# A change to a kernel

A Trainium2 kernel in raw Bass. Each change is traced through the code before it is run; then its result is given, and at the end why.

## The inputs

From the reference program:

~~~python
D_MODEL = 2048
BATCH = 1
SEQ = 128
DEPTH = 2
DEC_BATCH = 1
DEC_SEQ = 256
PAST_LEN = 128
GRID_W = 64
EXPAND = 2
E_MIX = EXPAND * D_MODEL
E_A = E_MIX // 2
E_B = E_MIX - E_A
HEAD_DIM = 128
N_HEADS_A = E_A // HEAD_DIM
NA_ROWS = 8
NA_COLS = 16
NA_QB = 16
NA_KS = NA_QB + NA_COLS
SHORT_CONV = 3
E_C = E_MIX
CONF_CONV = 31
N_EVEN = (DEPTH + 1) // 2
N_ODD = DEPTH // 2
ALPHA = (2.0 * DEPTH) ** 0.25
BETA = (8.0 * DEPTH) ** -0.25
LN_EPS = 1e-5
NEG_BIG = -1e30
kernel_name = "hybrid_natten_shortconv_conformer_dit_step"
_drawn_inputs = setup_inputs
def setup_inputs(seed: int = 0) -> dict:
    key = jax.random.key(seed)
    ks = jax.random.split(key, 24)
    f32 = jnp.float32
    nrm = lambda k, s: jax.random.normal(k, s, f32)
    return {
        "x_prompt": nrm(ks[0], (BATCH, SEQ, D_MODEL)),
        "x_sample": nrm(ks[1], (DEC_BATCH, DEC_SEQ, D_MODEL)),
        "cache_k": nrm(ks[2], (DEC_BATCH, N_EVEN, PAST_LEN, N_HEADS_A, HEAD_DIM)),
        "cache_v": nrm(ks[3], (DEC_BATCH, N_EVEN, PAST_LEN, N_HEADS_A, HEAD_DIM)),
        "c": nrm(ks[4], (DEC_BATCH, D_MODEL)),
        "c_ctx": nrm(ks[5], (D_MODEL,)),
        "w_ada": nrm(ks[6], (DEPTH, D_MODEL, 3 * D_MODEL)) * D_MODEL ** -0.5,
        "b_ada": nrm(ks[7], (DEPTH, 3 * D_MODEL)) * 0.01,
        "ln_g": 1.0 + 0.01 * nrm(ks[8], (DEPTH, D_MODEL)),
        "ln_b": 0.01 * nrm(ks[9], (DEPTH, D_MODEL)),
        "w_in_even": nrm(ks[10], (N_EVEN, D_MODEL, 4 * E_A + 4 * E_B)) * D_MODEL ** -0.5,
        "conv_short_w": nrm(ks[11], (N_EVEN, SHORT_CONV, E_B)) * SHORT_CONV ** -0.5,
        "rpb": 0.02 * nrm(ks[12], (N_EVEN, N_HEADS_A, 2 * NA_ROWS - 1, 2 * NA_COLS - 1)),
        "w_out_even": nrm(ks[13], (N_EVEN, E_MIX, D_MODEL)) * (E_MIX ** -0.5) * BETA,
        "w_in_odd": nrm(ks[14], (N_ODD, D_MODEL, 3 * E_C)) * D_MODEL ** -0.5,
        "conv_conf_w": nrm(ks[15], (N_ODD, CONF_CONV, E_C)) * CONF_CONV ** -0.5,
        "conv_conf_b": 0.01 * nrm(ks[16], (N_ODD, E_C)),
        "ln_conf_g": 1.0 + 0.01 * nrm(ks[17], (N_ODD, E_C)),
        "ln_conf_b": 0.01 * nrm(ks[18], (N_ODD, E_C)),
        "w_out_odd": nrm(ks[19], (N_ODD, E_C, D_MODEL)) * (E_C ** -0.5) * BETA,
    }
def setup_inputs(seed=0):
    import zlib
    import numpy as np
    out = dict(_drawn_inputs(seed))
    spreads = {}
    factors = {'cache_k': 4.48,
     'cache_v': 4.059,
     'b_ada': 5.251,
     'ln_g': 12.908,
     'ln_b': 12.911,
     'rpb': 200.0,
     'conv_conf_b': 23.292,
     'ln_conf_g': 200.0,
     'ln_conf_b': 200.0}
    for name, (base, spread) in spreads.items():
        noise = np.random.default_rng([zlib.crc32(name.encode()), seed]).standard_normal(out[name].shape)
        drawn = base * np.exp(spread * noise) if base else spread * noise
        out[name] = __import__('jax').numpy.asarray(drawn.astype(out[name].dtype))
    for name, factor in factors.items():
        out[name] = (out[name] * factor).astype(out[name].dtype)
    return out
~~~

## The kernel

This version passes the check below. Parts that the changes do not touch are left out, as marked.

~~~python
from contextlib import ExitStack
import concourse.bass as bass
from concourse import mybir
ALU = mybir.AluOpType
ACT = mybir.ActivationFunctionType
AX_X = mybir.AxisListType.X
F32 = mybir.dt.float32
F32R = mybir.dt.float32r
ds = bass.ds
P = 128
D = 2048
KD = D // P
TC, TL = 128, 256
T = TC + TL
E_MIX = 4096
KE = E_MIX // P
HEADS = 16
# ... lines 18 to 38 left out
class Phase:
    def __init__(self, before, bodies, order, first=0):
# ... lines 41 to 63 left out
    def used(self, i, s):
        return self.w(i, self.weights.index((s, self.parts - 1))) + 1 + RING
# ... lines 66 to 95 left out
EVEN = Phase(FIRST, HEADS, _order, first=1)
TOP_FREE = EVEN.w(HEADS - 1, 2 * 7 - 1) + 1 + RING
# ... lines 98 to 102 left out
LATE_CHUNK = HEADS - 1
# ... lines 104 to 120 left out
        _order += _strips([("g", _gate)], [(0, 0), (0, 1)])
        _gate += 1
ODD_TAIL = len(_order)
while _gate < KE - 4:
    _order += _strips([("g", _gate)], [(0, 0), (0, 1)])
    _gate += 1
_order += _strips([("g", _gate + n) for n in range(4)], [(n, q) for q in range(2) for n in range(4)])
ODD = Phase(OUT0, 1, _order)
ODD_STRIP = {name: s for s, name in enumerate(ODD_STRIPS)}
ODD_LAST = [ODD.weights.index((s, 1)) for s in range(ODD.nstrips)]
PAIRS_ODD = ODD.nw // 2
NORM_FROM = ODD_TAIL // 2 + 5
NORM = {NORM_FROM + n: range(4 * n, 4 * n + 4) for n in range(KE // 4)}
SPLIT = {PAIRS_ODD - 2 + n: range(4 * n, 4 * n + 4) for n in range(KE // 4)}
def odd_ready(n):
# ... lines 136 to 141 stand in the diff
           (2, 4): [("b", 0)], (2, 6): [("g", 2)], (3, 1): [("gate", 3)], (3, 3): [("g", 3)]}
B_BANKS, SHIFT_BANKS = (5, 6, 0), (4, 7, 4)
BY_TILE = OUT1.nw - RING
BY_DVE = (2, 2, 3)
EVEN_SECTIONS = [2, 1, 0, 3, 5, 6, 4, 7]
V_, K_, Q_, GA_, CG_, XIN_, BG_, GB_ = range(8)
ADDED = {}
for _t in range(KD):
    _body, _pair = (1, 3 + _t) if _t < 4 else (_t // 4 + 1, 1 + _t % 4) if _t < KD - 4 else (3, 6 + (_t > KD - 4))
    ADDED.setdefault((_body, _pair), []).append(_t)
POOLED = KD - 1
CALLS = (POOLED, KE - 2)
BEFORE = (0, KD)
CLEARED = (1, 2 + POOLED)
class Steps:
# ... lines 157 to 168 left out
def program(nc, xT, w_ada, w_in_even, w_out_even, w_in_odd, w_out_odd, params, ln_rows, conf_w, rpb,
            cache_k, cache_v, mask, ident, y, new_k, new_v):
    ctx = ExitStack()
    with ctx:
        sb = lambda name, shape, dt=F32: nc.alloc_sbuf_tensor(name, [P] + shape, dt)
        sem = lambda name: ctx.enter_context(nc.semaphore(name))
# ... lines 175 to 181 left out
        h_hi = placed("h_hi", [KD, T], F32R, at)
        h_lo = placed("h_lo", [KD, T], F32R, at + KD * T * 4)
# ... lines 184 to 200 left out
        mod_next = sb("mod_next", [2, KD, 2])
# ... lines 202 to 206 left out
        full = [placed(f"full{e}", [T], F32, at + e * T * 4) for e in range(2)]
# ... lines 208 to 234 left out
        kT, qT = (scratch(n, [TC]) for n in ("kT", "qT"))
# ... lines 236 to 242 left out
        bias = scratch("bias", [2, TL])
# ... lines 244 to 248 left out
        PADW = T + 3 * HALO
        up = [scratch(f"up{e}", [PADW]) for e in range(2)]
# ... lines 251 to 266 left out
        bank = [nc.alloc_psum_tensor(f"bank{b}", [P, 512], F32) for b in range(8)]
# ... lines 268 to 271 left out
        made = [bank[b][:, 0:T] for b in (B_V, B_MISC, 3)]
        skew = nc.dram_tensor("skew", (HEADS, N_DR, GRID_W, SKEW_W), F32, kind="Internal").ap()
        gates = nc.dram_tensor("gates", (KE, P, T), F32, kind="Internal").ap()
        gate_line = nc.dram_tensor("gate_line", (2, D), F32, kind="Internal").ap()
        window = skew.rearrange("h r q c -> h r (q c)")[:, :, GRID_W - 1:GRID_W - 1 + GRID_W * (SKEW_W - 1)]\
            .rearrange("h r (q c) -> h q r c", q=GRID_W)[:, :, :, 0:GRID_W]
        def slot_of(ph, k):
            return FIRST_SLOTS[k] if ph is FIRST and k < FIRST.nw else ph.w(0, k) % RING
        def strip_of(ph, s):
            return bank[{CG_: B_V, XIN_: B_MISC}[s]] if ph is FIRST and s in (CG_, XIN_) else STRIP[s % RING]
        def tile_chunk(i, n):
            return x[:, 4 * i:4 * i + 4, n * P:(n + 1) * P]
        def result(n, i):
            if not n:
                return tile_chunk(i, n)
            m = (n - 1) * OUT1.bodies + i
            return raw_flat[m // 2][:, m % 2 * WIDE:(m % 2 + 1) * WIDE].rearrange("p (a b) -> p a b", b=P)
        def pooled(n, i):
# ... lines 290 to 295 stand in the diff
        raw_landed = [sem(f"raw_landed{s}") for s in range(RING)]
        slots_found = sem("slots_found")
        map_landed = [sem(f"map_landed{m}") for m in range(MAP_RING)]
        map_used = sem("map_used")
        hi_ready = sem("hi_ready")
        lo_ready = [sem("lo_ready_even"), sem("lo_ready_odd")]
        slab_used = sem("slab_used")
        ada_used = sem("ada_used")
        bank_free = [sem(f"bank_free{s}") for s in range(RING)]
        x_landed = [sem(f"x_landed{j}") for j in range(GROUPS)]
        eye_landed, params_landed = sem("eye_landed"), sem("params_landed")
        cond_cleared = sem("cond_cleared")
        conf_w_landed = sem("conf_w_landed")
        cond_ready = sem("cond_ready")
        rows_out, turned, mod_ready = sem("rows_out"), sem("turned"), sem("mod_ready")
        gates_stored, gates_landed = [sem(f"gates_stored{e}") for e in range(2)], [sem(f"gates_landed{e}") for e in range(4)]
        consts_ready = sem("consts_ready")
        dve_step = sem("dve_step")
        full_ready, top_ready = sem("full_ready"), sem("top_ready")
        h_ready = sem("h_ready")
# ... lines 316 to 326 left out
        gate_known, gate_stored, b_row_landed = (sem(n) for n in ("gate_known", "gate_stored", "b_row_landed"))
        gate_rows_landed = [sem(f"gate_rows_landed{i}") for i in range(OUT1.bodies)]
        g_row_landed = [sem(f"g_row_landed{i}") for i in range(OUT1.bodies)]
        tile_done, tile_gated, chunk_ready, chunk_counted, chunk_weighted = (
            sem(n) for n in ("tile_done", "tile_gated", "chunk_ready", "chunk_counted", "chunk_weighted"))
        var_known, deviation_known, shift_known, shifted, scaled_out = (
            sem(n) for n in ("var_known", "deviation_known", "shift_known", "shifted", "scaled_out"))
        b_kept = sem("b_kept")
        applied, weighted_last, applied_last = (sem(n) for n in ("applied", "weighted_last", "applied_last"))
        eps_ready, rstd_tile_ready = sem("eps_ready"), sem("rstd_tile_ready")
        kv_stored, kt_free, y_stored = sem("kv_stored"), sem("kt_free"), sem("y_stored")
        osplit_top, osplit_ready = sem("osplit_top"), sem("osplit_ready")
        z_added, z_ready, x_scaled, total_ready = (sem(n) for n in ("z_added", "z_ready", "x_scaled", "total_ready"))
        pool_centered = sem("pool_centered")
        mean_done, centered, squared, square_used, scaled, x_ready = (
# ... lines 342 to 348 stand in the diff
        un_ready, us_ready, mixed_ready = (sem(n) for n in ("un_ready", "us_ready", "mixed_ready"))
        def evicted(eng, ph, i, s):
            b, value = ph.bank(i, s)
            eng.wait_ge(bank_free[b], value + 1)
        def low_half(eng, ph, i, k):
            slot, _ = ph.raw(i, "w", k)
            mine = slot_of(ph, k)
            eng.wait_ge(hi_ready, ph.w(i, k) + 1)
            eng.tensor_tensor(w_lo[mine][:], raw[slot][:], w_hi[mine][:].bitcast(F32), ALU.subtract)\
               .then_inc(lo_ready[k % 2], 1)
        block = ctx.enter_context(nc.Block())
        @block.sync
        def _(sp):
            sp.dma_start(par[:], params).then_inc(params_landed, 16)
            sp.dma_start(eyes[:], ident).then_inc(eye_landed, 16)
# ... lines 364 to 411 left out
            for i in range(ODD.bodies):
                for r, (_, s, _) in enumerate(ODD.order):
                    kind, c = ODD_STRIPS[s]
                    load(ODD, i, r, slab_of(ODD, r, w_in_odd, c + "abg".index(kind) * KE))
# ... lines 416 to 418 left out
            for n in range(TILES):
                for i in range(OUT1.bodies):
                    if i < BY_DVE[n]:
                        sp.wait_ge(applied, sum(BY_DVE[:n]) + i + 1)
# ... lines 423 to 427 left out
            sp.wait_ge(kv_stored, 32 * HEADS)
        @block.tensor
        def _(pe):
# ... lines 431 to 453 left out
            def map_slots(j, q):
                if q == 0 and j:
                    pe.wait_ge(rows_out, j)
                first = MAPS.index((j, q))
# ... lines 458 to 474 left out
            def ahead(k, t0, t1):
                slab(FIRST, 0, k, h_hi, h_lo, (h_ready, 0), t0, t1)
# ... lines 477 to 490 left out
            pe.wait_ge(h_ready, KD)
# ... lines 492 to 498 left out
            def even_head(i, first):
                def strip(s):
                    k = EVEN.weights.index((s, 0))
                    slab(EVEN, i, k, h_hi, h_lo)
                    slab(EVEN, i, k + 1, h_hi, h_lo)
                if first:
                    slab(FIRST, 0, 2 * BG_, h_hi, h_lo, None, 0, SLAB_K // 2)
                    evicted(pe, FIRST, 0, CG_)
                else:
                    for k in range(8):
                        slab(EVEN, i, k, h_hi, h_lo)
# ... lines 510 to 512 left out
                if first:
                    slab(FIRST, 0, 2 * BG_, h_hi, h_lo, None, SLAB_K // 2, SLAB_K)
# ... lines 515 to 526 left out
                for k in range(2 * BG_ + first, 2 * BG_ + 3):
                    slab(EVEN, i, k, h_hi, h_lo)
                slab(EVEN, i, 2 * BG_ + 3, h_hi, h_lo)
                pe.wait_ge(pt_ready, i + 1)
                pe.wait_ge(vk_ready, i + 1)
                pe.matmul(bank[B_V][:, 0:TC], vk[:, 0, :], probT[:, 6, :], start=True, stop=True)
                for j, v in enumerate((vk[:, 1, :], vk[:, 2, :], cv[:])):
                    mm = pe.matmul(bank[B_V][:, TC:T].rearrange("p (a b) -> p a b", a=2), v, probT[:, j:j + 4:3, :],
# ... lines 535 to 633 left out
            def ahead(k, t):
                slab(ODD, 0, k, h_hi, h_lo, (h_ready, KD) if k in (0, 3) else None, t, t + 1)
            HIGH_FIRST = 3
            for t in range(HIGH_FIRST):
                pe.wait_ge(top_ready, KD + t + 1)
                for k in range(3):
                    if not t:
                        odd, ready = ODD.low(0, k)
                        pe.wait_ge(bank_free[ODD.bank(0, k)[0]], ODD.bank(0, k)[1])
                        pe.wait_ge(lo_ready[odd], ready)
                    slot, out = ODD.w(0, k) % RING, STRIP[ODD.bank(0, k)[0]][:, 0:T]
                    pe.matmul(out, w_hi[slot][:, t, :], h_hi[:, t, :], start=(t == 0), stop=False)
                    pe.matmul(out, w_lo[slot][:, t, :], h_hi[:, t, :], start=False, stop=False)
                pe.wait_ge(h_ready, KD + t + 1)
                for k in range(3):
                    slot, out = ODD.w(0, k) % RING, STRIP[ODD.bank(0, k)[0]][:, 0:T]
                    pe.matmul(out, w_hi[slot][:, t, :], h_lo[:, t, :], start=False, stop=False)
            for k, t in RAMP[3 * HIGH_FIRST:]:
                ahead(k, t)
            for k in range(6, ODD.nw):
                slab(ODD, 0, k, h_hi, h_lo)
# ... lines 655 to 669 left out
        def _(act):
            act.sem_inc(slab_used, RING)
            def split_high(ph, i, pair):
                for k in (2 * pair, 2 * pair + 1):
                    high_half(ph, i, k)
            def high_half(ph, i, k):
# ... lines 676 to 682 left out
                act.activation(w_hi[mine][:], raw[slot][:], ACT.Copy).then_inc(hi_ready, 1)
# ... lines 684 to 688 left out
            for t in range(KD):
                act.wait_ge(full_ready, t + 1)
                act.activation(h_hi[:, t, :], full[t % 2][:], ACT.Copy).then_inc(top_ready, 1)
# ... lines 692 to 696 left out
            def even_head(i, first):
# ... lines 698 to 701 left out
                def split_out(s, context, high, done):
                    act.wait_ge(slab_used, ph.used(i, s))
                    act.activation(context[:], strip_of(ph, s)[:, 0:TC], ACT.Copy)
                    act.activation(high[:, 0:TL], strip_of(ph, s)[:, TC:T], ACT.Copy).then_inc(done, 1)
                if first:
                    high_half(FIRST, 0, 12)
                else:
                    last_gate(i - 1)
                    split_high(EVEN, i, 1)
                    split_high(EVEN, i, 2)
                    split_high(EVEN, i, 3)
                act.wait_ge(kt_free, i + 1)
                split_out(K_, kT, k_hi, k_top)
                if not first:
                    split_high(EVEN, i, 4)
                split_out(Q_, qT, q_hi, q_top)
                act.wait_ge(cache_landed, 32 * i + 32)
                act.activation(k_hi[:, TL:TL + P], kcT[:], ACT.Copy).then_inc(cache_top, 1)
# ... lines 720 to 722 left out
                if not first:
                    split_high(EVEN, i, 5)
                strip_out(CG_, o[:, ds(i + HEADS, 1), :], ACT.Copy)
                if first:
                    split_high(FIRST, 0, 7)
                if not first:
                    split_high(EVEN, i, 6)
                    split_high(EVEN, i, 7)
                act.wait_ge(max_ready, i + 1)
                for n, (a, b) in enumerate(((0, 3), (3, 6), (6, 7))):
                    p = prob[:, a * P:b * P]
                    act.activation(p, p, ACT.Exp, bias=stat[:, 0, n:n + 1],
                                   accum_out=stat[:, 1, n:n + 1]).then_inc(exp_ready, 1)
                act.wait_ge(recip_ready, i + 1)
                for n, (a, b) in enumerate(((0, 3), (3, 6), (6, 7))):
                    p = prob[:, a * P:b * P]
                    ins = act.activation(p, p, ACT.Copy, scale=stat[:, 3, n:n + 1])
                ins.then_inc(p_ready, 1)
                split_high(FIRST if first else EVEN, i, 8)
# ... lines 742 to 745 left out
            act.wait_ge(head_done, HEADS // 2 + 1)
            for k in range(4):
                act.activation(o_hi[:, k, :], o[:, k, :], ACT.Copy).then_inc(osplit_top, 1)
            for k in range(4, SLAB_K):
                act.activation(o_hi[:, k, :], o[:, k, :], ACT.Copy).then_inc(osplit_top, 1)
            last_gate(HEADS - 1)
            act.wait_ge(head_done, HEADS)
            for k in range(SLAB_K, HEADS - 1):
                act.activation(o_hi[:, k, :], o[:, k, :], ACT.Copy).then_inc(osplit_top, 1)
            def out_projection(ph):
                def advance(k):
                    if k == HEADS - 1:
                        act.wait_ge(head_done, HEADS + 1)
                    act.activation(o_hi[:, k, :], o[:, k, :], ACT.Copy).then_inc(osplit_top, 1)
                for i in range(ph.bodies):
                    for pair in range(8):
                        split_high(ph, i, pair + 1)
                        if i == 0:
                            for k in TOP_STEPS.get(pair, ()):
                                advance(k)
                        for t in ADDED.get((i, pair), ()):
# ... lines 767 to 772 stand in the diff
                    if not n:
                        act.wait_ge(rstd_ready, 2)
                        act.wait_ge(gate_stored, 32)
                    act.dma_start(gate_rows[:, :, part_n], gate_line[:, part_n].rearrange("(o c) d -> o c d", o=1)
                                  .partition_broadcast(P)).then_inc(gate_rows_landed[n], 16)
                elif row == "g":
                    if not n:
                        for e in range(2):
                            act.wait_ge(gates_stored[e], 16 * (KE // 2 + 1))
                    act.dma_start(g_row[:, part_n], ln_rows[0:1, part_n].partition_broadcast(P)).then_inc(g_row_landed[n], 16)
                else:
                    act.wait_ge(mixed_ready, KE)
                    act.dma_start(b_row[:], ln_rows[1:2, :].partition_broadcast(P)).then_inc(b_row_landed, 16)
            def tile_projection():
                for i in range(OUT1.bodies):
                    for pair in range(8):
# ... lines 789 to 791 left out
                        if not (i == OUT1.bodies - 1 and pair == 7):
                            split_high(OUT1, i, pair + 1)
# ... lines 794 to 799 left out
                for n in range(TILES):
                    act.wait_ge(var_known, n + 1)
                    act.activation(deviation[:, n:n + 1], tile_mean_var[:, n, 1:2], ACT.Sqrt, bias=eps[:])\
                       .then_inc(deviation_known, 1)
                    act.wait_ge(shift_known, n + 1)
                    for i in range(BY_DVE[n], OUT1.bodies):
                        chunk = tile_chunk(i, n)
                        act.activation(chunk, chunk, ACT.Identity, bias=shift_tile[:, n:n + 1],
                                       scale=rstd_tile[:, n:n + 1]).then_inc(scaled_out, 1)
            def square_of(call, t, src, ready, count):
                act.wait_ge(ready, count + t + 1)
                if BEFORE[call] + t >= 2:
                    act.wait_ge(square_used, BEFORE[call] + t - 1)
                act.activation(square[t % 2][:], src[:, t, :], ACT.Square).then_inc(squared, 1)
            def root(call, to, inverse):
                act.wait_ge(inv_var_ready, call + 1)
                act.activation(to, inverse, ACT.Sqrt).then_inc(rstd_ready, 1)
            def affine(layer, t):
                g, b = (par_of(n)[:, layer * KD + t:layer * KD + t + 1] for n in ("ln_g", "ln_b"))
# ... lines 819 to 831 stand in the diff
                act.sem_inc(gates_stored[e], 16)
            def gate_out(s, c):
                act.wait_ge(slab_used, ODD.used(0, s))
                act.wait_ge(gates_stored[c % 2], 16 * (c // 2 + 1))
                b, _ = ODD.bank(0, s)
                act.activation(sg[c % 2][:], STRIP[b][:, 0:T], ACT.Silu).then_inc(bank_free[b], 1)
                evicted(act, ODD, 0, s)
                act.dma_start(gates[c], sg[c % 2][:]).then_inc(gates_stored[c % 2], 16)
            def sigmoid_out(s, c):
                act.wait_ge(slab_used, ODD.used(0, s))
                if c >= 2:
                    evicted(act, ODD, 0, ODD_STRIP["a", c - 2])
                b, _ = ODD.bank(0, s)
                act.activation(sig[c % 2][:], STRIP[b][:, 0:T], ACT.Sigmoid).then_inc(bank_free[b], 1)
            def gate_in(k):
# ... lines 847 to 850 left out
            def odd_step(n):
                for k in SPLIT.get(n, ()):
                    act.wait_ge(mixed_ready, k + 1)
                    if k == 0:
                        act.wait_ge(slab_used, ODD.w(0, ODD.nw - 5) + 1 + RING)
                    if k == KD // 2:
                        act.wait_ge(slab_used, OUT1.w0 + RING)
                    act.activation(o_hi[:, k, :], o[:, k, :], ACT.Copy).then_inc(osplit_top, 1)
                for k in NORM.get(n, ()):
                    g, b = (par_of(name)[:, k:k + 1] for name in ("conf_g", "conf_lb"))
                    act.wait_ge(un_ready, k + 1)
                    act.activation(o[:, k, :], o[:, k, :], ACT.Silu, bias=b, scale=g).then_inc(us_ready, 1)
                    if 4 <= k + 2 < KE:
                        gate_in(k + 2)
            for n in range(PAIRS_ODD):
# ... lines 866 to 870 left out
                if n > 1:
                    split_high(ODD, 0, n + 1)
                if 3 <= n < KD + 3:
                    affine(0, n - 3)
                if 5 <= n < KD + 5:
                    act.wait_ge(x_tiles_ready, n - 4)
                    act.activation(x[:, n - 5, :], bank[B_S0][:, 0:T], ACT.Copy, scale=ALPHA).then_inc(x_turned, 1)
                if n == KD + 5:
                    act.wait_ge(gate_spread, 1)
                    act.activation(gate_turned[:], bank[B_S0][:, 0:P], ACT.Copy).then_inc(gate_copied, 1)
# ... lines 881 to 902 left out
        def _(dve):
            steps = Steps()
            def step(ins):
                ins.then_inc(dve_step, 1)
                dve.wait_ge(dve_step, steps.passed())
            def alternate(ins, chains=2, starts=False):
                ins.then_inc(dve_step, 1)
                passed = steps.passed()
                if not starts:
                    dve.wait_ge(dve_step, passed - (chains - 1))
            def split_low(ph, i, pair):
                low_half(dve, ph, i, 2 * pair)
            def modulate(layer, t):
                if t >= 2:
                    dve.wait_ge(h_ready, layer * KD + t - 1)
                for c, (a, b) in enumerate(((0, TC), (TC, T))):
                    ins = dve.tensor_scalar(full[t % 2][:, a:b], x[:, t, a:b],
                                            mod[:, 3 * layer + 1, t, c:c + 1], mod[:, 3 * layer, t, c:c + 1],
                                            ALU.mult, ALU.add)
                ins.then_inc(full_ready, 1)
            def input_low(layer, t):
# ... lines 924 to 931 stand in the diff
                bb = par_of("b_ada")[:, a * KD:b * KD].rearrange("p (s t c) -> p s t c", t=KD, c=1)\
                    .to_broadcast([P, b - a, KD, 2])
                for s in range(a, b):
                    bs = par_of("b_ada")[:, s * KD:(s + 1) * KD].rearrange("p (t c) -> p t c", c=1)\
                        .to_broadcast([P, KD, 2])
                    step(dve.tensor_tensor(mod[:, s, :, :], mod[:, s, :, :], bs, ALU.add))
                for s in range(a, b):
                    if s % 3 == 1:
                        step(dve.tensor_scalar(mod[:, s, :, :], mod[:, s, :, :], 1.0, None, ALU.add))
            dve.memset(ones[:], 1.0).then_inc(consts_ready, 1)
            dve.wait_ge(params_landed, 16)
            def row_out(j):
                if j >= 2:
                    dve.wait_ge(turned, j - 1)
                dve.wait_ge(map_used, PARTS * (j + 1))
                dve.tensor_copy(rows[:, j % 2, :], bank[B_S1][:, 0:CHUNK]).then_inc(rows_out, 1)
            def finish(j):
                dve.wait_ge(turned, j + 1)
                for a in range(2):
# ... lines 951 to 953 left out
                    ins = dve.scalar_tensor_tensor(mod[:, a, 2 * j:2 * j + 2, :], got, float(a), bb, ALU.add, ALU.add)
# ... lines 955 to 961 left out
            step(dve.memset(cx[:], 0.0))
            mod_flat = mod[:].rearrange("p s t c -> p (s t c)")
            def even_head(i, first, folded_before):
# ... lines 965 to 969 left out
                def map_ahead():
# ... lines 971 to 973 left out
                    for t in range(2):
                        for c in range(2):
# ... lines 976 to 979 left out
                            else:
                                ins = dve.scalar_tensor_tensor(to, w, by, to, ALU.mult, ALU.add)
# ... lines 982 to 1014 left out
                mix = o[:, ds(i + HEADS, 1), :].rearrange("p a b -> p (a b)")
# ... lines 1016 to 1018 left out
                dve.tensor_tensor(cx[:, 1:1 + TC], xin[:, 0:TC], mix[:, 0:TC], ALU.mult)
                ins = dve.tensor_tensor(cx[:, 2 + TC:2 + T], xin[:, TC:T], mix[:, TC:T], ALU.mult)
# ... lines 1021 to 1024 left out
                for qt, b in ((0, B_S0), (1, B_S1)):
                    at0 = qt * 3 * P
                    dve.scalar_tensor_tensor(prob[:, at0:at0 + TL], bank[b][:, 0:TL], SCALE, bias[:, qt, :],
                                             ALU.mult, ALU.add)
                    dve.tensor_scalar(prob[:, at0 + TL:at0 + 3 * P], bank[b][:, TL:3 * P], SCALE, None, ALU.mult)
                step(dve.tensor_scalar(prob[:, 6 * P:7 * P], bank[B_MISC][:, 0:P], SCALE, None, ALU.mult))
                dve.tensor_reduce(stat[:, 2, 0:2], prob[:, 0:6 * P].rearrange("p (a b) -> p a b", a=2), AX_X, ALU.max)
                step(dve.tensor_reduce(stat[:, 2, 2:3], prob[:, 6 * P:7 * P], AX_X, ALU.max))
# ... lines 1033 to 1036 left out
                for tap in range(3):
                    wt = par_of("short_w")[:, ds(i + tap * KD, 1)]
                    for a, b, z in ((0, TC, 0), (TC, T, 1)):
# ... lines 1040 to 1042 left out
                        else:
                            ins = dve.scalar_tensor_tensor(dst, src, wt, dst, ALU.mult, ALU.add)
                    step(ins)
                turn_probabilities(i)
                dve.wait_ge(slab_used, EVEN.used(i, BG_))
                ins = dve.tensor_tensor(mix, mix, STRIP[BG_ % RING][:, 0:T], ALU.mult)
# ... lines 1049 to 1051 left out
            def low_out(i, s, high, low, done):
                dve.wait_ge(done, i + 1)
                dve.tensor_tensor(low[:, 0:TL], STRIP[s % RING][:, TC:T], high[:, 0:TL].bitcast(F32), ALU.subtract)\
# ... lines 1055 to 1069 left out
            def head_out(i):
                mix = o[:, ds(i + HEADS, 1), :].rearrange("p a b -> p (a b)")
                evicted(dve, EVEN, i, GB_)
                step(dve.tensor_tensor(mix, mix, sgb[:], ALU.mult))
# ... lines 1074 to 1084 left out
            def turn_folded(i):
# ... lines 1086 to 1088 left out
                dve.tensor_reduce(fold_sum[0:32, :], folded[0:32, :].rearrange("p (a b) -> p a b", b=32), AX_X, ALU.add)\
# ... lines 1090 to 1103 left out
            def split_mixed(layer, k):
                dve.wait_ge(osplit_top, layer * KE + k + 1)
# ... lines 1106 to 1109 left out
            head_out(HEADS - 1)
            def odd_step(n):
                def scale(k):
                    dve.wait_ge(mean_taken, k + 1)
                    dve.tensor_tensor(o[:, k, :], o[:, k, :], rstd_bank, ALU.mult).then_inc(un_ready, 1)
                for k in NORM.get(n, ()):
                    dve.tensor_tensor(o[:, k, :], o[:, k, :], mean_bank, ALU.subtract).then_inc(mean_taken, 1)
                    if k % 4:
                        scale(k - 1)
                    if k % 4 == 3:
                        scale(k)
                for k in SPLIT.get(n, ()):
                    split_mixed(1, k)
            def out_projection(ph):
                def body(i, first):
                    for pair in range(8):
                        if 1 <= pair < 5:
                            late_product(i, pair - 1)
                        split_low(ph, i, pair + 1)
                        if first:
                            for k in LOW_STEPS.get(pair, ()):
                                split_mixed(0, k)
                            if pair == 0:
                                turn_folded(HEADS - 1)
# ... lines 1134 to 1139 stand in the diff
                            next_modulation()
                        if i == 1 and pair == 2:
                            dve.wait_ge(pivot_ready, 1)
                            step(dve.tensor_scalar(bank[B_S0][:, 0:T], bank[B_S1][:, 0:T], 1.0 / P, None, ALU.mult))
                            for t in range(4):
                                dve.wait_ge(z_added, t + 1)
                                dve.tensor_tensor(x[:, t, :], x[:, t, :], bank[B_S0][:, 0:T], ALU.subtract)\
                                   .then_inc(z_ready, 1)
                        if i == 1 and pair in (3, 4, 5):
                            for t in range(4 * pair - 8, 4 * pair - 4):
                                dve.scalar_tensor_tensor(x[:, t, :], x[:, t, :], ALPHA, bank[B_S0][:, 0:T],
                                                         ALU.mult, ALU.subtract).then_inc(x_scaled, 1)
                        for s in {6: (0, 1), 7: (2, 3)}.get(pair, ()):
                            t = 4 * i + s
                            dve.wait_ge(slab_used, ph.used(i, s))
                            dve.wait_ge(x_scaled, t + 1)
                            for c, (a, b) in reversed(tuple(enumerate(((0, TC), (TC, T))))):
                                g = mod[:, 2, t, c:c + 1]
                                ins = dve.scalar_tensor_tensor(x[:, t, a:b], STRIP[s][:, a:b], g, x[:, t, a:b],
                                                               ALU.mult, ALU.add)
# ... lines 1160 to 1168 left out
            def late_product(i, m):
                slot, turn = OUT0.raw(i, "a", m)
                dve.wait_ge(raw_landed[slot], 16 * (turn + 1))
                for c in range(2):
# ... lines 1173 to 1175 left out
                    else:
                        ins = dve.scalar_tensor_tensor(to, w, by, to, ALU.mult, ALU.add)
                ins.then_inc(ada_used, 1)
                dve.wait_ge(ada_used, OUT0.a(i, m) + 1 + RING)
            def sum_late():
                dve.wait_ge(part_turned, 1)
                for h, b in enumerate((B_V, B_MISC)):
                    at0 = LATE_CHUNK * 8 + 4 * KD + 4 * h
                    ins = dve.tensor_reduce(mod_flat[:, at0:at0 + 4],
                                            bank[b][:, 0:4 * P].rearrange("p (a b) -> p a b", a=4), AX_X, ALU.add)
                step(ins)
                ada_bias((5, 6))
                dve.sem_inc(gate_known, 1)
            def next_modulation():
                g, b = (par_of(n)[:, 0:KD].rearrange("p (t c) -> p t c", c=1).to_broadcast([P, KD, 2])
                        for n in ("ln_g", "ln_b"))
                step(dve.tensor_tensor(mod_next[:, 0, :, :], mod[:, 4, :, :], g, ALU.mult))
                step(dve.tensor_tensor(mod_next[:, 1, :, :], mod[:, 4, :, :], b, ALU.mult))
                step(dve.tensor_tensor(mod_next[:, 1, :, :], mod_next[:, 1, :, :], mod[:, 3, :, :], ALU.add))
            def moments(call, width, mean=None):
                dve.wait_ge(mean_done, 1)
                dve.tensor_scalar(pivot[:], bank[B_S1][:, 0:T], 1.0 / width, None, ALU.mult).then_inc(mean_known, 1)
                dve.wait_ge(mean_known, call + 1)
                step(dve.scalar_tensor_tensor(rstd[:], bank[B_S1][:, 0:T], 1.0 / width, pivot[:], ALU.mult, ALU.mult))
                if mean is not None:
                    step(dve.tensor_copy(mean, pivot[:]))
                dve.wait_ge(square_used, BEFORE[call] + (KE if call == 1 else KD))
                step(dve.scalar_tensor_tensor(rstd[:], bank[B_S0][:, 0:T], 1.0 / width, rstd[:], ALU.mult, ALU.subtract))
                dve.reciprocal(rstd[:], rstd[:]).then_inc(inv_var_ready, 1)
            def token_moments(call):
# ... lines 1206 to 1208 left out
                step(dve.tensor_tensor(square_col, mean_col, mean_col, ALU.mult))
                dve.wait_ge(square_used, BEFORE[call] + KD)
                step(dve.scalar_tensor_tensor(var_col, bank[B_S0][:, T:T + 3], 1.0 / D, square_col,
                                              ALU.mult, ALU.subtract))
                dve.reciprocal(var_col, var_col).then_inc(inv_var_ready, 1)
                dve.wait_ge(mean_spread, call // 2 + 1)
            def mean_to_pool():
                dve.tensor_copy(pivot[:], bank[B_S1][:, 0:T]).then_inc(mean_known, 1)
            def center(t):
                dve.tensor_tensor(x[:, t, :], x[:, t, :], bank[B_S1][:, 0:T], ALU.subtract).then_inc(centered, 1)
            def scale(t):
                dve.tensor_tensor(x[:, t, :], x[:, t, :], bank[B_S0][:, 0:T], ALU.mult).then_inc(scaled, 1)
            def normalise_input():
                center(0)
                mean_to_pool()
                dve.wait_ge(rstd_spread, 1)
                for t in range(KD):
                    if t < 2:
                        dve.wait_ge(centered, t + 1)
                    else:
# ... lines 1229 to 1243 stand in the diff
                input_low(1, KD - 1)
            def tile_projection():
                def gated(i, n):
                    if i < OUT1.bodies - 1 and n == TILES - 1:
                        dve.wait_ge(slab_used, OUT1.w(i, OUT1.nw - 1) + 1 + RING)
                    else:
                        dve.wait_ge(tile_done, (TILES - 1) * i + n + 1)
                    made_tile = bank[TILE_BANKS[i % 2][n]][:]
                    dve.tensor_tensor(made_tile, made_tile, gate_rows[:, min(n, 1), i * WIDE:(i + 1) * WIDE], ALU.mult)\
                       .then_inc(tile_gated, 1)
                    dve.wait_ge(tile_gated, TILES * i + n + 1)
                    chunk = tile_chunk(i, n)
                    dve.tensor_tensor(chunk, chunk, made_tile.rearrange("p (a b) -> p a b", b=P), ALU.add)\
                       .then_inc(chunk_ready, 1)
                    dve.wait_ge(chunk_ready, TILES * i + n + 1)
                    dve.bn_stats(chunk_stats[:, n, 6 * i:6 * i + 6], chunk).then_inc(chunk_counted, 1)
                def normalised(n):
# ... lines 1261 to 1268 left out
                    before = sum(BY_DVE[:n])
                    for i in range(BY_DVE[n]):
                        if i == 2:
                            dve.wait_ge(applied, before + 1)
                        dve.scalar_tensor_tensor(bank[SHIFT_BANKS[i]][:], g_row[:, i * WIDE:(i + 1) * WIDE],
                                                 shift_tile[:, n:n + 1], bank[B_BANKS[i]][:],
                                                 ALU.mult, ALU.add).then_inc(shifted, 1)
# ... lines 1276 to 1279 left out
                def weighted_shift(n, i):
                    before = sum(BY_DVE[:n])
# ... lines 1282 to 1287 left out
                    dve.scalar_tensor_tensor(result(n, i), chunk, rstd_tile[:, n:n + 1], bank[SHIFT_BANKS[i]][:]
                                             .rearrange("p (a b) -> p a b", b=P), ALU.mult, ALU.add).then_inc(applied, 1)
# ... lines 1290 to 1296 left out
                            if not pair:
                                dve.wait_ge(gate_rows_landed[i - 1], 16)
                                dve.wait_ge(x_turned, KD)
                            gated(i - 1, pair)
                        elif i == OUT1.bodies - 1 and pair < 6:
                            if pair == 3:
                                dve.wait_ge(b_row_landed, 16)
                            b = pair - 3
                            dve.tensor_copy(bank[B_BANKS[b]][:], b_row[:, b * WIDE:(b + 1) * WIDE]).then_inc(b_kept, 1)
                dve.wait_ge(b_kept, 3)
                for odd in range(2):
                    dve.wait_ge(lo_ready[odd], OUT1.low(OUT1.bodies - 1, OUT1.nw - 2 + odd)[1])
                dve.wait_ge(gate_rows_landed[-1], 16)
                for landed in g_row_landed:
                    dve.wait_ge(landed, 16)
                for n in range(TILES):
# ... lines 1313 to 1321 stand in the diff
            for e in range(2):
                step(dve.memset(acc[e], 0.0))
            dve.wait_ge(conf_w_landed, 16)
            def conv_tap(e, c, tap):
                src = up[e][:, tap:tap + PADW - 2 * HALO]
                wt = cw[:, ds(c, 1), tap:tap + 1].rearrange("p a b -> p (a b)")
                a = acc[tap % 2]
                if tap == 0:
                    ins = dve.tensor_scalar(a, src, wt, par_of("conf_b")[:, ds(c, 1)], ALU.mult, ALU.add)
                elif tap == 1:
                    for a0, b0, z in ((0, TC, 0), (TC, T, HALO)):
                        ins = dve.scalar_tensor_tensor(a[:, a0 + z:b0 + z], src[:, a0 + z:b0 + z], wt, pivot[:, a0:b0],
                                                       ALU.mult, ALU.subtract)
                elif tap < TAPS - 1:
                    ins = dve.scalar_tensor_tensor(a, src, wt, a, ALU.mult, ALU.add)
# ... lines 1337 to 1340 left out
                for a0, b0, z in ((0, TC, 0), (TC, T, HALO)):
                    ins = dve.scalar_tensor_tensor(to[:, a0:b0], src[:, a0 + z:b0 + z], wt, a[:, a0 + z:b0 + z],
                                                   ALU.mult, ALU.add)
                step(ins)
                for a0, b0, z in ((0, TC, 0), (TC, T, HALO)):
                    ins = dve.tensor_tensor(to[:, a0:b0], to[:, a0:b0], acc[1][:, a0 + z:b0 + z], ALU.add)
                ins.then_inc(u_ready, 1)
                dve.wait_ge(u_ready, c + 1)
            def product(c):
                s = ODD_STRIP["a", c]
                dve.wait_ge(slab_used, ODD.used(0, s))
                evicted(dve, ODD, 0, s + 1)
                b, _ = ODD.bank(0, s)
                u = up[c % 2]
                dve.tensor_tensor(u[:, HALO:HALO + TC], STRIP[b][:, 0:TC], sig[c % 2][:, 0:TC], ALU.mult)
                dve.tensor_tensor(u[:, 2 * HALO + TC:2 * HALO + T], STRIP[b][:, TC:T], sig[c % 2][:, TC:T], ALU.mult)\
                   .then_inc(bank_free[b], 1)
                evicted(dve, ODD, 0, s)
            product(0)
            for c in range(KE):
                for tap in range(TAPS):
                    conv_tap(c % 2, c, tap)
                if c == 1:
                    dve.wait_ge(pivot_ready, 2)
                    step(dve.tensor_scalar(pivot[:], bank[B_S1][:, 0:T], 1.0 / P, None, ALU.mult))
                    for t in range(2):
                        ins = dve.tensor_tensor(o[:, t, :], o[:, t, :], pivot[:], ALU.subtract)
# ... lines 1368 to 1372 left out
            odd, ready = ODD.low(0, 2 * NORM_FROM)
            dve.wait_ge(lo_ready[odd], ready)
            for n in range(NORM_FROM, PAIRS_ODD):
                split_low(ODD, 0, n + 1)
# ... lines 1377 to 1379 left out
        def _(pool):
# ... lines 1381 to 1387 left out
            pool.wait_ge(h_ready, KD - 3)
# ... lines 1389 to 1395 left out
            def bias_of(i):
                for r in range(ROWS):
                    rows = slice(r % 2 * GRID_W, (r % 2 + 1) * GRID_W)
                    band = window[ds(i, 1), :, ROWS - 1 - r:2 * ROWS - 1 - r, :].rearrange("a q r c -> (a q) r c")
                    pool.dma_start(bias[rows, r // 2, :].rearrange("p (k c) -> p k c", k=ROWS), band)\
                        .then_inc(bias_landed, 16)
                pool.wait_ge(bias_landed, 16 * (ROWS + 1) + i * (16 * ROWS))
                pool.tensor_tensor(bias[:], bias[:], msk[:], ALU.add).then_inc(bias_ready, 1)
            def fold_partials(i):
                pool.wait_ge(ada_used, EVEN.a(i, PARTS - 1) + 1 + RING)
                pool.sem_inc(fold_go, 1)
                for n, half in enumerate((64, 32)):
                    pool.dma_start(part[0:half], part[half:2 * half], accum_op=ALU.add).then_inc(part_folded, 16)
# ... lines 1409 to 1411 left out
            def context_out(i, first=False):
# ... lines 1413 to 1416 left out
                pool.dma_start(nv_v[:, ds(i * P, P)], vk[:, 0, :]).then_inc(kv_stored, 16)
                pool.dma_start(new_k[ds(i, 1)].rearrange("a d t -> (a d) t"), kT[:]).then_inc(kv_stored, 16)
                if not first:
                    fold_partials(i)
                pool.wait_ge(kv_stored, 32 * i + 32)
# ... lines 1422 to 1425 left out
            pool.wait_ge(h_ready, KD)
            for dr in range(N_DR):
                pool.wait_ge(slab_used, 6 + dr + 1 + RING)
                skew_of(1, HEADS, dr, dr + 1)
            context_out(0, True)
            with pool.Fori(1, HEADS) as i:
# ... lines 1432 to 1436 left out
            def add_with_square(call, t, src, ready, count):
                pool.wait_ge(ready, count + t + 1)
                pool.wait_ge(total_ready, CLEARED[call] + t)
                pool.tensor_tensor(total[:], total[:], src[:, t, :], ALU.add).then_inc(total_ready, 1)
                pool.wait_ge(squared, BEFORE[call] + t + 1)
                pool.wait_ge(energy_ready, CLEARED[call] + t)
                pool.tensor_tensor(energy[:], energy[:], square[t % 2][:], ALU.add).then_inc(energy_ready, 1)
# ... lines 1444 to 1456 left out
            def out_projection(ph):
# ... lines 1458 to 1467 left out
                pool.wait_ge(head_done, HEADS + 1)
                pool.wait_ge(fold_turned, 2 * (HEADS - 1) - 1)
# ... lines 1470 to 1472 left out
            def tile_projection():
# ... lines 1474 to 1495 left out
                for n in range(TILES):
                    for i in range(BY_DVE[n], OUT1.bodies):
# ... lines 1498 to 1501 left out
                        pool.tensor_tensor(result(n, i), chunk, row_chunk(b_row, i), ALU.add).then_inc(applied_last, 1)
            out_projection(OUT0)
            pool.dma_start(cw[:], conf_w).then_inc(conf_w_landed, 16)
            odd, ready = ODD.low(0, 0)
            pool.wait_ge(lo_ready[odd], ready)
            low_half(pool, ODD, 0, 2)
            pool.wait_ge(mean_known, 1)
            for t in range(2, KD):
                pool.tensor_tensor(x[:, t, :], x[:, t, :], pivot[:], ALU.subtract).then_inc(pool_centered, 1)
                if t == KD - 5:
                    low_half(pool, ODD, 0, 3)
            low_half(pool, ODD, 0, 5)
            clear_sums(1, E_MIX)
            odd, ready = ODD.low(0, 4)
            pool.wait_ge(lo_ready[odd], ready)
            for n in range(2, PAIRS_ODD):
                if n < NORM_FROM:
                    low_half(pool, ODD, 0, 2 * n + 2)
                low_half(pool, ODD, 0, 2 * n + 3)
# ... lines 1521 to 1544 left out
_OUTS = [("y", (T, D)), ("new_k", (HEADS, P, TC)), ("new_v", (1, 1, TC, HEADS, P))]
def kernel(**inputs):
# ... lines 1547 to 1591 left out
    return (y[None, 0:TC], y[None, TC:T], r["out_new_k_dram"].transpose(2, 0, 1)[None, None], r["out_new_v_dram"])
~~~

## The check

Each version is built for the chip and then run in the instruction-level simulator with its race detector on. The run must end, and the outputs must be finite and agree with the reference within bounds. A version can fail by a data race, a semaphore race, a deadlock, NaN or inf, wrong values, a read of memory that it has not written, or a refusal by the build. The simulator fills memory that was never written with NaN and refuses most reads of bytes that still belong to an earlier tile. The race detector takes semaphore waits and drains, with what follows from them, as order. Queue order serves between TensorE's matmuls and transposes, except in the row-tile case below; on another engine it does not order a compute instruction's write after an earlier compute instruction's read, whatever the distance. It also counts as data races, when nothing orders them, two engines on one PSUM bank and 32-partition quadrant, reads included; two matmuls from different row tiles of one tiling mode into one bank and quadrant; and two Pool instructions in which different Q7 cores both read or both write the same 16 partitions, the cores being counted from each operand's start partition. A wait on an engine's compute instruction covers its earlier compute instructions. Most reads of SBUF or PSUM bytes last written under another tensor's name are refused, padding included.

## Change 1, to the kernel above

~~~diff
--- before.py
+++ after.py
@@ -136,6 +136,8 @@
     return [(s, name) for s, name in enumerate(ODD_STRIPS) if ODD_LAST[s] in (2 * n - 2, 2 * n - 1)]
 OUT1 = Phase(ODD, 4, OUT_SLABS)
 TILES = T // P
+CONTEXT_BY_ACT = (3, 5, 7, 9, 11, 13, 15)
+LOW_IN_RAMP = 13
 WIDE = 4 * P
 TILE_BANKS = ((5, 6, 0), (1, 2, 3))
 ROWS_IN = {(0, 3): [("gate", 0)], (1, 0): [("g", 0)], (1, 2): [("gate", 1)], (1, 6): [("g", 1)], (2, 2): [("gate", 2)],
@@ -290,6 +292,10 @@
             return n * OUT1.bodies - sum(BY_DVE[:n]) + i - BY_DVE[n]
         def row_chunk(row, i):
             return row[:, i * WIDE:(i + 1) * WIDE].rearrange("p (a b) -> p a b", b=P)
+        def made_of(t):
+            return made[t % 3] if t else full[0][:]
+        def context_by_dve(t):
+            return t - sum(n < t for n in CONTEXT_BY_ACT)
         def par_of(name):
             a, b = PARAMS[name]
             return par[:, a:b]
@@ -342,7 +348,8 @@
             sem(n) for n in ("mean_done", "centered", "squared", "square_used", "scaled", "x_ready"))
         u_ready, pivot_ready, pivot_applied, energy_ready = (
             sem(n) for n in ("u_ready", "pivot_ready", "pivot_applied", "energy_ready"))
-        mean_taken, mean_known, context_ready = sem("mean_taken"), sem("mean_known"), sem("context_ready")
+        mean_taken, mean_known = sem("mean_taken"), sem("mean_known")
+        context_ready, context_by_act = sem("context_ready"), sem("context_by_act")
         inv_var_ready, rstd_ready = sem("inv_var_ready"), sem("rstd_ready")
         sums_ready, mean_col_ready, mean_spread, rstd_spread = (
             sem(n) for n in ("sums_ready", "mean_col_ready", "mean_spread", "rstd_spread"))
@@ -767,6 +774,7 @@
                             square_of(0, t, x, z_ready, 0)
                             if t == KD - 2:
                                 act.activation(rstd[:, T - 1:T], ones[:, 0:1], ACT.Sqrt)
+                                split_high(ODD, 0, 1)
             def row_in(row, n):
                 part_n = slice(n * WIDE, (n + 1) * WIDE)
                 if row == "gate":
@@ -819,13 +827,23 @@
                 act.activation(x[:, t, :], x[:, t, :], ACT.Identity, bias=b, scale=g).then_inc(x_ready, 1)
             out_projection(OUT0)
             root(0, rstd_col, var_col)
-            split_high(ODD, 0, 1)
             for t in range(KD):
-                act.wait_ge(context_ready, t + 1)
-                act.activation(made[t % 3][:, TC:T], x[:, t, TC:T], ACT.Identity,
+                if t and t not in CONTEXT_BY_ACT:
+                    act.wait_ge(context_ready, context_by_dve(t) + 1)
+                else:
+                    act.wait_ge(scaled, t + 1)
+                if t >= 3:
+                    act.wait_ge(h_ready, KD + t - 2)
+                act.activation(made_of(t)[:, TC:T], x[:, t, TC:T], ACT.Identity,
                                bias=mod_next[:, 1, t, 1:2], scale=mod_next[:, 0, t, 1:2]).then_inc(full_ready, 1)
+                if t in CONTEXT_BY_ACT:
+                    act.activation(made_of(t)[:, 0:TC], x[:, t, 0:TC], ACT.Identity,
+                                   bias=mod_next[:, 1, t, 0:1], scale=mod_next[:, 0, t, 0:1]).then_inc(context_by_act, 1)
+                    act.wait_ge(context_by_act, CONTEXT_BY_ACT.index(t) + 1)
+                else:
+                    act.wait_ge(context_ready, context_by_dve(t) + 1)
                 act.wait_ge(full_ready, KD + t + 1)
-                act.activation(h_hi[:, t, :], made[t % 3], ACT.Copy).then_inc(top_ready, 1)
+                act.activation(h_hi[:, t, :], made_of(t), ACT.Copy).then_inc(top_ready, 1)
                 if t in (10, 11):
                     high_half(ODD, 0, t - 6)
             for e in range(2):
@@ -924,8 +942,9 @@
                 dve.wait_ge(top_ready, layer * KD + t + 1)
                 dve.wait_ge(full_ready, layer * KD + t + 1)
                 if layer:
-                    dve.wait_ge(context_ready, t + 1)
-                dve.tensor_tensor(h_lo[:, t, :], made[t % 3] if layer else full[t % 2][:], h_hi[:, t, :].bitcast(F32),
+                    dve.wait_ge(*((context_by_act, CONTEXT_BY_ACT.index(t) + 1) if t in CONTEXT_BY_ACT else
+                                  (context_ready, context_by_dve(t) + 1)))
+                dve.tensor_tensor(h_lo[:, t, :], made_of(t) if layer else full[t % 2][:], h_hi[:, t, :].bitcast(F32),
                                   ALU.subtract).then_inc(h_ready, 1)
             def ada_bias(sections):
                 a, b = sections
@@ -1134,6 +1153,10 @@
                                 ada_bias((2, 5))
                         if i == ph.bodies - 1 and pair == 6:
                             sum_late()
+                        if i == 2 and pair == 0:
+                            dve.wait_ge(kv_stored, 32 * HEADS)
+                            for e in range(2):
+                                step(dve.memset(up[e][:], 0.0))
                         if i == 0 and pair == 5:
                             for t in range(4):
                                 dve.tensor_scalar(x[:, t, :], x[:, t, :], ALPHA, None, ALU.mult).then_inc(x_scaled, 1)
@@ -1229,15 +1252,16 @@
                         dve.wait_ge(pool_centered, t - 1)
                     scale(t)
                     dve.wait_ge(scaled, t + 1)
-                    if t >= 3:
-                        dve.wait_ge(h_ready, KD + t - 2)
-                    dve.tensor_scalar(made[t % 3][:, 0:TC], x[:, t, 0:TC], mod_next[:, 0, t, 0:1],
-                                      mod_next[:, 1, t, 0:1], ALU.mult, ALU.add).then_inc(context_ready, 1)
+                    if t not in CONTEXT_BY_ACT:
+                        if t >= 3:
+                            dve.wait_ge(h_ready, KD + t - 2)
+                        dve.tensor_scalar(made_of(t)[:, 0:TC], x[:, t, 0:TC], mod_next[:, 0, t, 0:1],
+                                          mod_next[:, 1, t, 0:1], ALU.mult, ALU.add).then_inc(context_ready, 1)
                     if t == 0:
                         center(1)
                     else:
                         input_low(1, t - 1)
-                    if t == 12:
+                    if t == LOW_IN_RAMP:
                         odd, ready = ODD.low(0, 2)
                         dve.wait_ge(lo_ready[odd], ready)
                         low_half(dve, ODD, 0, 4)
@@ -1313,9 +1337,6 @@
                     gated(OUT1.bodies - 1, n)
                     normalised(n)
             out_projection(OUT0)
-            dve.wait_ge(kv_stored, 32 * HEADS)
-            for e in range(2):
-                step(dve.memset(up[e][:], 0.0))
             token_moments(0)
             normalise_input()
             step(dve.memset(pivot[:], 0.0))
~~~

### Trace

**Step 1. Hunks in order.**
- Constants `CONTEXT_BY_ACT` (seven odd tiles) and `LOW_IN_RAMP` = 13.
- `made_of(t)`: SBUF `full[0]` at t=0, otherwise PSUM `made[t % 3]`; `context_by_dve(t)` is an index.
- New semaphore `context_by_act`.
- ACT, OUT0: `split_high(ODD, 0, 1)` moves to after `square_of` for t = KD-2.
- ACT ramp: new waits, and both halves of odd tiles from 3 up written by ACT.
- DVE `input_low`: its wait follows the writer, its operand follows `made_of`.
- DVE OUT0, i=2, pair 0: the `kv_stored` wait and the two `up` memsets arrive.
- DVE `normalise_input`: context write skipped for ACT's tiles; `low_half` of k=4 moves from t=12 to t=13.
- The old `kv_stored` wait and memsets after OUT0 go.

**Step 2. Counts.** DVE writes contexts for 0, 1, 2, 4, 6, 8, 10, 12, 14: nine increments. `context_by_dve(0)`=0, wait 1; t=1 waits 2; t=2 waits 3; t=4 gives 4-1=3, wait 4, the fourth; t=14 gives 14-6=8, wait 9, the last. ACT's index runs 0 for t=3 to 6 for t=15, waits 1 to 7. Every count matches. No printed line outside the hunks waits on `context_ready`; the old total of 16 is asked nowhere visible. Each semaphore has one incrementing engine, so no foreign increment meets a wait.

**Step 3. Can ACT and DVE meet on a PSUM bank within one tile?** At t=1 both write bank B_MISC. ACT first does `act.wait_ge(context_ready, context_by_dve(t) + 1)`, here 2, so DVE's write is complete. At t=3 only ACT writes B_V; DVE's next touch is `input_low(1, 3)`, behind `top_ready` KD+4, `full_ready` KD+4 and `context_by_act` 1. At t=0 ACT goes after `scaled` 1 while DVE may write `[0:TC]`, but `full[0]` is SBUF, the halves are disjoint, and the bank rule is a PSUM rule. ACT's later whole-tile read waits for `context_ready` 1 and `full_ready` KD+1. Nothing collides.

**Step 4. Reuse after three tiles.** For t=4, `made[1]` was used by t=1. DVE waits `h_ready` KD+2, its own increment from `input_low(1, 1)`, which had itself waited `top_ready` KD+2, hence ACT's read. For t=3, ACT waits `h_ready` KD+1 before the first write of B_V. That increment is DVE's, later in its queue than `sum_late`, whose read of B_V is therefore complete; PE's writes there were before `part_turned`. For t=15, ACT waits KD+13, tile 12 read. A same-engine write after a read on ACT is ordered through DVE's wait on `top_ready`. This holds for both new half writes.

**Step 5. Does ACT read complete x and mod_next?** `scaled` t+1 is on DVE's in-place `scale(t)`, so x[:, t, :] is final. `mod_next` columns 0 and 1 were both written by `next_modulation` with `step`, earlier on DVE. The operands are [P,1] scale and bias, legal for an ACTIVATE, and fp32 output to PSUM is legal. `affine(0, t)` later overwrites x[:, t, :] on ACT. Its predecessors must be complete: the right-half read is covered by `full_ready`, the new left-half read by `act.wait_ge(context_by_act, ...)`, DVE's read by the `context_ready` wait. Without that `context_by_act` wait the overwrite would be unordered; it is present.

**Step 6. Is there a wait cycle in the ramp?** DVE at t: scale(t), optional context, `input_low(1, t-1)`. For t=3: scale(3), then input_low(2) needs ACT's tile 2, which needs context 3, issued at t=2. ACT tile 3 needs scaled 4 and h_ready KD+1, both already available. For t=15: input_low(14) needs ACT tile 14, which needs scaled 15, context 9 and h_ready KD+12; all precede. After the loop input_low(15) needs ACT tile 15, needing scaled 16 and h_ready KD+13. No cycle.

**Step 7. k=4 low half at t=13.** `low_half` needs hi_ready for k=4, issued by ACT after tile 10. That needs slot reuse, with the exact wait inside `high_half` omitted; the PE lines use `w_hi[slot][:, t, :]` for early tiles with slabs 0 to 2, so slab 0 does not need the tail of the ramp. DVE has issued `input_low` through tile 12 by then. It also waits for Pool's k=2 half, done before the centering. Pool's k=3 needs only hi k=3; its k=5 comes after centering. Going from 12 to 13 only delays DVE; nothing DVE needs for tile 13 waits on k=4.

**Step 8. Moved `split_high(ODD, 0, 1)`.** ADDED puts t=14 at (3, 7). In that iteration `split_high(ph, i, pair + 1)` with pair=7 runs first and supplies ODD slabs 0 and 1; then slabs 2 and 3. The hi_ready numbering stays in order. Could this block something DVE needs? Slots of slabs 2 and 3 depend on OUT0's closing slabs, whose high halves ACT already issued and whose low halves do not follow from `root`. The square for t=14 is issued before it; ADDED puts t=15 at (3, 7) too, so ACT's square for t=15 comes after it. `root` comes only later. No cycle appears.

**Step 9. Early clearing of `up`.** Up is scratch, so other names may own its bytes. Even-head DMA reads of kT and vk are covered by `dve.wait_ge(kv_stored, 32 * HEADS)`. That count is reached by Pool's last `context_out`, which does not wait for OUT0 body 2, so DVE cannot hang there. The head arithmetic is finished before `head_out(HEADS - 1)`, and `turn_folded(HEADS - 1)` runs at i=0. What lives between i=2 and the old place includes the late product, the sums and the squares. `late_product` accumulates through bodies 2 and 3; whether its target shares bytes with `up` depends on omitted allocations. The printed lines show no overlap. `step` orders both memsets, and `product(0)` writes up much later on the same engine.

**Step 10. `full[0]` revived.** It was last used in layer 0. Both halves are written afresh under the name `full0` before ACT's read, so neither stale nor unwritten bytes are read. What lies at `at + e * T * 4` is omitted. If a live tensor shared it, that tensor would be harmed; in particular, zero pads in `up`, now cleared before this write as they also were before the change. The memset was ahead of `normalise_input` in both versions, so the new risk is only `full[0]` itself. After use, DVE has waited for ACT's read, so later tenants that DVE writes would be ordered on that side.

**Step 11. Weighing.** Counts, bank ownership, reuse and the x overwrite close by printed waits. The two open points are address overlaps: `full0` against live data in the normalising ramp, and `up` against data of OUT0 bodies 2 and 3. Neither is shown by a line. The riskiest new access is ACT's write of both halves of an odd tile into a `made` bank; `act.wait_ge(h_ready, KD + t - 2)` closes it. The forecast is a pass, with the remaining doubt in the hidden placements.

Verdict before the run: it passes the check (chance of passing: 77 in 100).

### Result

The version passed the check. It also gave the right result on a Trainium2 chip.

## Why change 1 passed

A near version failed with a data race:

~~~text
PsumBankConflict: PSUM bank conflict (core 0): Activation WRITE(bank4) and the earlier DVE WRITE(bank4) both use PSUM bank 4, partitions 0-31, and nothing orders them: the earlier instruction is DVE instruction #1951 and engine Activation is only synchronized with DVE instructions through #1950.
[cut]
~~~

From that version to this one:

~~~diff
--- before.py
+++ after.py
@@ -293,4 +293,6 @@
         def row_chunk(row, i):
             return row[:, i * WIDE:(i + 1) * WIDE].rearrange("p (a b) -> p a b", b=P)
+        def made_of(t):
+            return made[t % 3] if t else full[0][:]
         def context_by_dve(t):
             return t - sum(n < t for n in CONTEXT_BY_ACT)
@@ -827,11 +829,14 @@
             root(0, rstd_col, var_col)
             for t in range(KD):
-                act.wait_ge(scaled, t + 1)
+                if t and t not in CONTEXT_BY_ACT:
+                    act.wait_ge(context_ready, context_by_dve(t) + 1)
+                else:
+                    act.wait_ge(scaled, t + 1)
                 if t >= 3:
                     act.wait_ge(h_ready, KD + t - 2)
-                act.activation(made[t % 3][:, TC:T], x[:, t, TC:T], ACT.Identity,
+                act.activation(made_of(t)[:, TC:T], x[:, t, TC:T], ACT.Identity,
                                bias=mod_next[:, 1, t, 1:2], scale=mod_next[:, 0, t, 1:2]).then_inc(full_ready, 1)
                 if t in CONTEXT_BY_ACT:
-                    act.activation(made[t % 3][:, 0:TC], x[:, t, 0:TC], ACT.Identity,
+                    act.activation(made_of(t)[:, 0:TC], x[:, t, 0:TC], ACT.Identity,
                                    bias=mod_next[:, 1, t, 0:1], scale=mod_next[:, 0, t, 0:1]).then_inc(context_by_act, 1)
                     act.wait_ge(context_by_act, CONTEXT_BY_ACT.index(t) + 1)
@@ -839,5 +844,5 @@
                     act.wait_ge(context_ready, context_by_dve(t) + 1)
                 act.wait_ge(full_ready, KD + t + 1)
-                act.activation(h_hi[:, t, :], made[t % 3], ACT.Copy).then_inc(top_ready, 1)
+                act.activation(h_hi[:, t, :], made_of(t), ACT.Copy).then_inc(top_ready, 1)
                 if t in (10, 11):
                     high_half(ODD, 0, t - 6)
@@ -940,5 +945,5 @@
                     dve.wait_ge(*((context_by_act, CONTEXT_BY_ACT.index(t) + 1) if t in CONTEXT_BY_ACT else
                                   (context_ready, context_by_dve(t) + 1)))
-                dve.tensor_tensor(h_lo[:, t, :], made[t % 3] if layer else full[t % 2][:], h_hi[:, t, :].bitcast(F32),
+                dve.tensor_tensor(h_lo[:, t, :], made_of(t) if layer else full[t % 2][:], h_hi[:, t, :].bitcast(F32),
                                   ALU.subtract).then_inc(h_ready, 1)
             def ada_bias(sections):
@@ -1251,5 +1256,5 @@
                         if t >= 3:
                             dve.wait_ge(h_ready, KD + t - 2)
-                        dve.tensor_scalar(made[t % 3][:, 0:TC], x[:, t, 0:TC], mod_next[:, 0, t, 0:1],
+                        dve.tensor_scalar(made_of(t)[:, 0:TC], x[:, t, 0:TC], mod_next[:, 0, t, 0:1],
                                           mod_next[:, 1, t, 0:1], ALU.mult, ALU.add).then_inc(context_ready, 1)
                     if t == 0:
~~~

The likeliest break is in ACT's ramp. `made` lies in PSUM, and ACT writes `[:, TC:T]` of a tile whose `[:, 0:TC]` DVE writes. Disjoint columns do not help: the check forbids two engines on one bank and 32-partition quadrant unordered, and the PSUM page measures the same collision on trn2.

The near version waited only on `scaled`, t + 1. DVE issues `scale(t)`, then the context write, so that wait covers the scaling but not the next instruction. The message fits: ACT is synchronised through DVE #1950, the conflict is with #1951, both writes to bank 4. The pair is likely #1950 = `scale(t)` and #1951 = the context write, probably at t = 0; the message names no tile.

Here, for t = 1, 2, 4, 6, 8, 10, 12 and 14, `act.wait_ge(context_ready, context_by_dve(t) + 1)` (2 at t = 1, 9 at t = 14) precedes ACT's write. Tile 0 keeps the `scaled` wait, but `made_of(0)` is `full[0]` in SBUF, where disjoint halves do not conflict. In the tiles of `CONTEXT_BY_ACT` ACT writes both halves, and DVE's `input_low` waits on `context_by_act`. Reuse after three tiles is held by `h_ready`, KD + t - 2.

The trace in hindsight. The forecast was right. Step 3 decided it: it tied the bank at t = 1 to the `context_ready` wait of 2 and tile 0 to SBUF, though step 11 ranked the odd tiles' write as riskiest rather than that shared-bank pair. Step 5 is false in "Without that context_by_act wait the overwrite would be unordered": `input_low(1, 3)` waits for `context_by_act` 1 before its `h_ready` KD + 4, which ACT awaits at tile 6, before `affine(0, 3)`. The other counts hold: nine DVE contexts, seven by ACT. Steps 7 and 8 rested on left-out slot waits, steps 9 and 10 on left-out placements. The pass settles, for this check, the doubts over `full0` and the early clearing of `up`; the chip's right result agrees.

To carry over. When two engines each write part of one PSUM tile, check that the second's waits cover the first's write itself, not only the instruction before it; disjoint columns of one bank still collide, while disjoint halves in SBUF do not.
